# A change to a kernel

A Trainium2 kernel in raw Bass. Each change is traced through the code before it is run; then its result is given, and at the end why.

## The inputs

From the reference program:

~~~python
D_MODEL = 1024
BATCH = 1
SEQ = 512
DEPTH = 1
DEC_BATCH = 8
DEC_SEQ = 1
PAST_LEN = 4096
PAGE_SIZE = 128
MIX_WIDTH = D_MODEL
POOL_WIDTH = MIX_WIDTH // 2
POOL_GROUPS = 4
POOL_GROUP_DIM = POOL_WIDTH // POOL_GROUPS
POOL_WINDOWS = (2, 4, 8, 16)
POOL_BUF = max(POOL_WINDOWS) - 1
MLSTM_WIDTH = MIX_WIDTH - POOL_WIDTH
MLSTM_HEADS = 4
MLSTM_HEAD_DIM = MLSTM_WIDTH // MLSTM_HEADS
MLSTM_CHUNK = 64
N_MEM = 256
CA_HEADS = 4
CA_HEAD_DIM = D_MODEL // CA_HEADS
N_GROUPS = 4
EXPERTS_PER_GROUP = 4
N_EXPERTS = N_GROUPS * EXPERTS_PER_GROUP
TOP_K = 2
D_EXPERT = D_MODEL // 4
ALPHA = (2 * DEPTH) ** 0.25
BETA = (8 * DEPTH) ** -0.25
LN_EPS = 1e-5
GATE_OFF = POOL_WIDTH + 4 * MLSTM_WIDTH
IN_COLS = GATE_OFF + 2 * MLSTM_HEADS
kernel_name = "hymba_pool_mlstm_memxattn_hmoe_step"
F32 = jnp.float32
~~~

The reference program's inputs, by name, type and shape:

~~~text
x_prompt: float32 [1, 512, 1024]
x_sample: float32 [8, 1, 1024]
mem_prompt: float32 [1, 256, 1024]
cache_pool: float32 [1, 8, 15, 512]
state_mlstm_C: float32 [1, 8, 4, 128, 128]
state_mlstm_n: float32 [1, 8, 4, 128]
state_mlstm_m: float32 [1, 8, 4]
cache_mem_k: float32 [1, 8, 256, 4, 256]
cache_mem_v: float32 [1, 8, 256, 4, 256]
emb_ln_g: float32 [1024]
emb_ln_b: float32 [1024]
w_in: float32 [1, 1024, 2568]
b_i: float32 [1, 4]
b_f: float32 [1, 4]
pool_w: float32 [1, 4, 128, 128]
pool_scale: float32 [1, 512]
mlstm_norm_g: float32 [1, 512]
w_out: float32 [1, 1024, 1024]
ln1_g: float32 [1, 1024]
ln1_b: float32 [1, 1024]
ca_wq: float32 [1, 1024, 1024]
ca_wk: float32 [1, 1024, 1024]
ca_wv: float32 [1, 1024, 1024]
ca_wo: float32 [1, 1024, 1024]
ln2_g: float32 [1, 1024]
ln2_b: float32 [1, 1024]
w_gr: float32 [1, 1024, 4]
b_gr: float32 [1, 4]
w_er: float32 [1, 1024, 16]
b_er: float32 [1, 16]
w_gate: float32 [1, 16, 1024, 256]
w_up: float32 [1, 16, 1024, 256]
w_down: float32 [1, 16, 256, 1024]
ln3_g: float32 [1, 1024]
ln3_b: float32 [1, 1024]
~~~

## The kernel

This version passes the check below. Parts that the changes do not touch are left out, as marked.

~~~python
import numpy as np
import concourse.bass as bass
from concourse import mybir
from contextlib import ExitStack
F32 = mybir.dt.float32
BF16 = mybir.dt.bfloat16
U32 = mybir.dt.uint32
I32 = mybir.dt.int32
ALU = mybir.AluOpType
ACT = mybir.ActivationFunctionType
AX = mybir.AxisListType.X
D = 1024
NP_, NS = 512, 8
NTOK = NP_ + NS
TR = 128
NT = 5
SAMPLES = 3
# ... lines 18 to 21 left out
KC = D // 128
# ... lines 23 to 27 left out
NE, NG, EG = 16, 4, 4
DE = 256
C = 128
# ... lines 31 to 54 left out
LW = 3
# ... lines 56 to 59 left out
COLS = 396 + 128
# ... lines 61 to 63 left out
BIG = -3.0e38
NOROW = 4095
def rows_of(t):
    return NS if t == SAMPLES else TR
# ... lines 68 to 84 left out
        for n, lane, count, rank in PASS[p]:
# ... lines 86 to 96 left out
def layer_kernel(nc, a, o):
    (o_xp, o_xs, o_ppool, o_pC, o_pn, o_pm, o_pmk, o_pmv, o_spool, o_sC, o_sn, o_sm) = o
    ctx = ExitStack()
    with ctx:
        def sb(name, shape, dt=F32):
            return ctx.enter_context(nc.sbuf_tensor(name, shape, dt))
        def sem(name):
            return ctx.enter_context(nc.semaphore(name))
# ... lines 105 to 118 left out
        con = sb("con", [128, COLS])
# ... lines 120 to 125 left out
        smp = sb("smp", [128, 2560])
# ... lines 127 to 142 left out
        ps = [ctx.enter_context(nc.psum_tensor(f"ps{i}", [128, 512], F32)) for i in range(8)]
        RING_A, RING_D, MBANK = ps[0:3], ps[3:6], ps[6:8]
        ident = con[:, 0:128]
        invc = con[:, 256:320].rearrange("p (g c) -> p g c", g=4)
        def view(lo, n, pat=None, **kw):
# ... lines 148 to 167 left out
        memn = view(16878, 2048, "p (m d) -> p m d", m=2)
# ... lines 169 to 183 left out
        xturn = view(9376, NT * D, "p (t k q) -> p t k q", t=NT, k=KC)
        xg = view(6304, 3072, "p (s d) -> p s d", s=3)
        picks = view(6304, NT * C, "p (t c) -> p t c", t=NT)
        slots16 = con[:, 396:396 + C]
# ... lines 188 to 213 left out
        rt = smp[0:TR, 0:NT * 100].rearrange("p (t c) -> p t c", t=NT)
        lgT = smp[:, 512:512 + 2 * TR].rearrange("p (b c) -> p b c", b=2)
        Mb16 = sb("Mb16", [TR, NT, NE], BF16)
        dst = sb("dst", [TR, 2, NT], U32)
        tokg = smp[0:TR, 1024:1024 + 2 * LW * NT].rearrange("p (t k w) -> p t k w", t=NT, k=2)
        lists = smp[0:C, 1056:1056 + LW * NE].rearrange("p (e w) -> p e w", w=LW)
        list1 = smp[0:C, 1106:1106 + LW]
        flag = sb("flag", [1, 1], I32)
        turn = smp[0:1, 1001:1005]
        part3 = smp[:, 0:2 * NT].rearrange("p (t q) -> p t q", t=NT)
        mean3, square3 = smp[:, 16:16 + NT], smp[:, 24:24 + NT]
        sortc = smp[:, 2304:2304 + SORTC]
        lists2 = smp[:, 2400:2400 + LW * KCOL].rearrange("p (n w) -> p n w", w=LW)
        idx2 = smp[:, 2446:2446 + KCOL].bitcast(U32)
        chosen = smp[0:1, 2462:2462 + NSORT].bitcast(I32)
        eps = sb("eps", [128, 1])
        act_full, act_free, dve_full, dve_free = sem("act_full"), sem("act_free"), sem("dve_full"), sem("dve_free")
# ... lines 231 to 237 stand in the diff
        x3_centred, x3_scaled, last_ready, x_out, half_out = [sem(s) for s in ("x3_centred", "x3_scaled", "last_ready", "x_out", "half_out")]
        var_ready, rstd_ready = sem("var_ready"), sem("rstd_ready")
        out_done, beta_out = sem("out_done"), sem("beta_out")
        mk_out, mv_out, mask_out = sem("mk_out"), sem("mv_out"), sem("mask_out")
# ... lines 242 to 260 left out
        rt_act, rt_dve = sem("rt_act"), sem("rt_dve")
        mask_ready, dst_ready, lst_zero, lst_out, idx_in = [sem(s) for s in ("mask_ready", "dst_ready", "lst_zero", "lst_out", "idx_in")]
# ... lines 263 to 271 left out
        sortc_in, chosen_ready, idx2_ready, pick_known = [sem(s) for s in ("sortc_in", "chosen_ready", "idx2_ready", "pick_known")]
# ... lines 273 to 276 left out
        x3_in = [sem(f"x3_in{t}") for t in range(NT)]
# ... lines 278 to 314 left out
        def _(pe):
            na, nd = [0], [0]
            def bank_a():
                k = na[0]
                na[0] += 1
                if k >= 3:
                    pe.wait_ge(act_free, k - 2)
                return RING_A[k % 3]
            def bank_d():
                k = nd[0]
                nd[0] += 1
                if k >= 3:
                    pe.wait_ge(dve_free, k - 2)
                return RING_D[k % 3]
            mm = nc.tensor.matmul
# ... lines 330 to 333 left out
            def contract(out, lhs, rhs, n=KC):
                for k in range(n):
                    last = mm(out, lhs(k), rhs(k), start=(k == 0), stop=(k == n - 1))
                return last
            def project(name, cts, src=xT, groups=GRP):
                w = use_block(name)
                for ct in cts:
                    for c0, cn in groups:
                        bk = bank_a()
                        last = contract(bk[:, 0:cn], lambda k: w[:, k, ct * 128:ct * 128 + 128],
# ... lines 344 to 361 stand in the diff
                        else:
                            use_block(name)
                    last = mm(bk[:, :], memT[:, k, m * 128:m * 128 + 128], w[:, k, :], start=(k == 0), stop=(k == KC - 1))
                last.then_inc(act_full, 1)
                used[BI[name]] = (act_full, na[0])
                at["memory", name, m] = na[0]
            def transpose_cache():
                pe.wait_ge(cache_in, 16)
                bk = bank_d()
                n = NS * NPOOL
                for g in range(4):
                    last = nc.tensor.transpose(bk[:, g * n:g * n + n], cache[:, g * 128:g * 128 + 128], ident[0:n, 0:n])
                last.then_inc(dve_full, 1)
            def transpose_keys(m):
                pe.wait_ge(act_free, at["memory", "wk1", m])
                for q in range(2):
                    bk = bank_a()
                    for k in range(4):
                        last = nc.tensor.transpose(bk[:, k * 128:k * 128 + 128], mkn[:, m, (4 * q + k) * 128:(4 * q + k + 1) * 128], ident)
                    last.then_inc(act_full, 1)
            def transpose_x(t, ready, nth=None):
                pe.wait_ge(ready, t + 1 if nth is None else nth + 1)
                n = rows_of(t)
                for q in range(2):
                    bk = bank_a()
                    for k in range(4):
# ... lines 388 to 397 stand in the diff
            transpose_keys(0)
            memory_block("wv0", 1)
            transpose_keys(1)
            transpose_x(0, x0_ready)
            memory_block("wv1", 0)
            for t in (1, 2, 3):
                transpose_x(t, x0_ready)
            memory_block("wv1", 1)
            transpose_cache()
# ... lines 407 to 412 stand in the diff
                    for g in range(4):
                        k = 2 * g + j
                        last = mm(bk[32 * g:32 * g + 32, 0:cn], wg[:, 8 * k:8 * k + 32], xT[:, k, c0:c0 + cn], start=(j == 0), stop=(j == 1))
                last.then_inc(act_full, 1)
            gate_parts = na[0]
            project("q", range(1))
            pe.wait_ge(act_free, gate_parts)
            for c0, cn in GRP:
                bk = bank_a()
                mm(bk[0:36, 0:cn], con[:, 340:376], parts[:, c0:c0 + cn], start=True, stop=True).then_inc(act_full, 1)
            project("q", range(1, 4))
            project("k", range(4))
            qk_groups = na[0]
            w = use_block("v")
            for t in range(NQT):
                bk = bank_d()
                contract(bk[:, :], lambda k: xT[:, k, t * TR:t * TR + TR], lambda k: w[:, k, :]).then_inc(dve_full, 1)
            bk = bank_d()
            for k in range(KC):
                for h in range(H):
                    last = mm(bk[32 * h:32 * h + NS, 0:HD], xT[:, k, NP_:NTOK], w[:, k, h * HD:h * HD + HD], start=(k == 0), stop=(k == KC - 1))
# ... lines 434 to 443 left out
            nc.tensor.transpose(bk[0:NS, 44:48], frow[:, NP_:NTOK], ident[0:4, 0:4]).then_inc(dve_full, 1)
# ... lines 445 to 459 left out
            def scores(h):
                for t in range(NQT):
                    bk = bank_d()
                    mm(bk[:, 0:NP_ - t * TR], kT[:, h, t * TR:t * TR + TR], qT[:, h, t * TR:NP_], start=True, stop=True).then_inc(dve_full, 1)
# ... lines 464 to 528 left out
            for i, g in enumerate((2, 3, 1, 0)):
                pe.wait_ge(dif_done, i + 1)
                for c0, cn in GRP:
                    bk = bank_a()
                    mm(bk[:, 0:cn], poolw[:, g, :], uT[:, g, PADC + c0:PADC + c0 + cn], start=True, stop=True).then_inc(act_full, 1)
# ... lines 534 to 556 left out
            banks = []
            for name in WO:
                banks.append(bank_d())
                w = use_block(name)
                for k in (4, 5, 6, 2, 3, 1, 0):
                    if k == 2:
                        pe.wait_ge(act_free, na[0])
# ... lines 564 to 567 left out
            for name, bk in zip(WO, banks):
                w = wring[:, BI[name] % WR]
                mm(bk[0:TR, :], mixT[:, KC - 1, 0:TR], w[:, KC - 1, :], start=False, stop=True).then_inc(dve_full, 1)
# ... lines 571 to 591 left out
            pe.wait_ge(act_free, at["x2 rows", 2])
# ... lines 593 to 596 left out
            pe.wait_ge(act_free, na[0])
            project("wq0", range(4), groups=GRP[1:2])
            project("wq1", range(4), groups=GRP[1:2])
            pe.wait_ge(act_free, na[0])
# ... lines 601 to 607 left out
            pe.wait_ge(act_free, na[0])
# ... lines 609 to 669 left out
            def transpose_context():
                pe.wait_ge(ctx_copied, 1)
                bk = bank_a()
                for ec in range(2):
                    last = nc.tensor.transpose(bk[:, ec * 256:ec * 256 + 128], ctxs[:, ec * 128:ec * 128 + 128], ident)
                last.then_inc(act_full, 1)
                at["sample context"] = na[0]
            def router(t):
                n = rows_of(t)
                bk = bank_a()
                for j in range(2):
                    for g in range(4):
                        k = 2 * g + j
                        last = mm(bk[32 * g:32 * g + 32, 0:n], wr[:, 20 * k:20 * k + 32], xT[:, k, START[t]:START[t] + n], start=(j == 0), stop=(j == 1))
                last.then_inc(act_full, 1)
                at["router", t] = na[0]
            def router_rows(t, bk=None):
                n = rows_of(t)
                pe.wait_ge(act_free, at["router", t])
                bk = bk or bank_d()
                mm(bk[0:n, 0:20], lgT[:, t % 2, 0:n], con[:, 376:396], start=True, stop=True).then_inc(dve_full, 1)
                at.setdefault(("router rows", t), nd[0])
# ... lines 692 to 699 stand in the diff
                                  start=(i == 0), stop=(i == min(t, NT - 1)))
# ... lines 701 to 715 stand in the diff
            pe.wait_ge(act_free, contexts_early)
            WC = ("wc0", "wc1")
            rows_project(0, WC, ctxT)
            transpose_sample_scores()
            rows_project(1, WC[0:1], ctxT)
            transpose_sample_probs()
            transpose_x(0, x2_ready)
            rows_project(1, WC[1:2], ctxT, lambda: sample_context((0, 1, 2)))
            pe.wait_ge(act_free, at["x2 rows", 0])
# ... lines 725 to 728 left out
            transpose_x(1, x2_ready)
            sample_context((3, 4, 5))
            pe.wait_ge(act_free, at["x2 rows", 1])
            router(1)
            logits_bank = bank_d()
            at["router rows", 1] = nd[0]
# ... lines 735 to 738 left out
            count_choices(0)
            transpose_context()
            def samples_between():
                pe.wait_ge(act_free, at["sample context"])
                rows_samples(WC, ctxT)
            rows_project(4, WC[0:1], ctxT, samples_between)
# ... lines 745 to 771 stand in the diff
            def turn_rows(p):
                if p > 1:
                    pe.wait_ge(xgT_act, p)
                    pe.wait_ge(xgT_dve, p - 1)
                pe.wait_ge(xg_in[p % 3], 16 * -(-p // 3))
                for q in range(2):
                    for j in range(4):
                        kk = 4 * q + j
                        last = nc.tensor.transpose(ps[q][:, j * C:j * C + C], xg[:, p % 3, kk * 128:kk * 128 + 128], ident)
                    last.then_inc(xgT_full, 1)
            def columns(p):
                if len(PASS[p]) == 1:
                    return [(PASS[p][0][0] % WS, 0, C)]
# ... lines 785 to 849 left out
            for i, t in enumerate(LAST_NORM[1:]):
                pe.wait_ge(x3_in[t], 16)
                for q in range(2):
                    for c in range(2):
                        last = mm(ps[2 * i + q][:, :], ident, y_rows[:, t, c, q * 512:q * 512 + 512], start=(c == 0), stop=(c == 1))
                    last.then_inc(sum_full, 1)
        @block.sync
        def _(sp):
# ... lines 858 to 867 left out
                sp.dma_start(kvr[:, n % 3], kv_src[n].rearrange("(m p) h e -> p m (h e)", p=128)).then_inc(kv_in[n % 3], 16)
            def gate_up_load(e, n):
                s = n % WS
                sp.dma_start(gu[s][:, 0], one_expert(gate_w, e)).then_inc(gu_in[s], 16)
# ... lines 872 to 881 stand in the diff
                sp.dma_start(xn[:, t, :], xp[START[t]:START[t] + TR, :]).then_inc(x_in, 16)
            sp.dma_start(xn[0:NS, SAMPLES, :], a["x_sample"][:, 0, :]).then_inc(x_in, 16)
            sp.dma_start(gb[:, 0, :], a["emb_ln_g"].partition_broadcast(128)).then_inc(emb_in, 16)
            sp.dma_start(gb[:, 1, :], a["emb_ln_b"].partition_broadcast(128)).then_inc(emb_in, 16)
            block_load(2)
            sp.dma_start(cache, a["cache_pool"][0].rearrange("b r c -> (b r) c")).then_inc(cache_in, 16)
# ... lines 888 to 937 left out
            with sp.If(over > 0):
                sp.wait_ge(gu_full, NPASS)
                sp.wait_ge(lst_out, 16 * 2 * NT)
# ... lines 941 to 943 left out
                with sp.Fori(0, NE) as e:
# ... lines 945 to 948 left out
                    for c in range(NCH):
# ... lines 950 to 953 left out
                        sp.dma_start(list1.bitcast(U32).unsqueeze(1), lst_e[c * C:c * C + C, bass.ds(e, 1), :]).then_inc(ov_idx, 16)
                sp.wait_ge(ov_go, NE * NCH + 1)
# ... lines 956 to 960 left out
            sp.dma_start(o_xs.rearrange("b one d -> (b one) d"), y_rows[0:NS, SAMPLES, 0, :]).then_inc(x_out, 16)
# ... lines 962 to 977 left out
        def _(act):
            nf = [0]
            steps = [0]
            A = nc.scalar.activation
            def full():
                k = nf[0]
                nf[0] += 1
                act.wait_ge(act_full, k + 1)
                return RING_A[k % 3]
            def link(ins):
# ... lines 988 to 997 stand in the diff
                A(dstn[:, m, hf * 512:hf * 512 + 512], bk[:, :], ACT.Copy).then_inc(act_free, 1)
                act.wait_ge(act_free, nf[0])
                out = (o_pmk if name == "k" else o_pmv)[0, 0].rearrange("(m p) h e -> p m (h e)", p=128)
                act.dma_start(out[:, m, hf * 512:hf * 512 + 512], dstn[:, m, hf * 512:hf * 512 + 512]).then_inc(mk_out if name == "k" else mv_out, 16)
            def take_keys(m):
                for q in range(2):
                    bk = full()
                    A(mkT[:, 4 * q:4 * q + 4, m * 128:m * 128 + 128], bk[:, :].rearrange("p (k c) -> p k c", k=4), ACT.Copy).then_inc(act_free, 1)
            def take_x(t):
                n = rows_of(t)
                for q in range(2):
                    bk = full()
# ... lines 1010 to 1033 left out
            act.wait_ge(small_in, 16 * 13)
# ... lines 1035 to 1038 left out
            act.wait_ge(act_free, nf[0])
# ... lines 1040 to 1044 left out
            A(trow[:, 0:NP_], trow[:, 0:NP_], ACT.Exp, scale=-1.0).then_inc(rows_act, 1)
# ... lines 1046 to 1064 left out
            def take_og(cts):
                for ct in cts:
                    for c0, cn in GRP:
                        bk = full()
                        A(sgT[:, ct, c0:c0 + cn], bk[:, 0:cn], ACT.Exp, scale=-1.0).then_inc(act_free, 1)
            def finish_og(cts):
                act.wait_ge(act_free, nf[0])
                x = sgT[:, cts[0]:cts[1] + 1, :]
                link(A(x, x, ACT.Ln, bias=1.0))
                A(x, x, ACT.Exp, scale=-1.0).then_inc(sig_done, 1)
# ... lines 1075 to 1077 left out
            A(sg8[:, 20:24], sg8[:, 8:12], ACT.Exp, scale=-1.0).then_inc(sgate_exp, 1)
# ... lines 1079 to 1128 left out
            for n in range(NQ):
                bk = full()
                act.wait_ge(nmax_done, n + 1)
                A(Er[:, n % 4, :], bk[:, 0:NM], ACT.Exp, bias=mx4[:, n % 4:n % 4 + 1], accum_out=mx4[:, 4 + n % 4:5 + n % 4]).then_inc(act_free, 1)
# ... lines 1133 to 1141 left out
            A(Es, RING_D[(at["sample scores"] - 1) % 3][0:32, 0:NM], ACT.Exp, bias=mx4[0:32, 0:1], accum_out=mx4[0:32, 4:5]).then_inc(s_exp, 1)
            def take_router(t):
                n = rows_of(t)
                bk = full()
                if t >= 2:
                    act.wait_ge(dve_full, at["router rows", t - 2])
                A(lgT[:, t % 2, 0:n], bk[:, 0:n], ACT.Identity, bias=colv[:, 10:11]).then_inc(act_free, 1)
            def route_exp(n):
                r = rt[0:rows_of(n), n, :]
                act.wait_ge(rt_dve, 2 * n + 1)
                A(r[:, 20:24], r[:, 20:24], ACT.Exp, accum_out=r[:, 92:93]).then_inc(rt_act, 1)
                act.wait_ge(rt_dve, 2 * n + 2)
                A(r[:, 93:94], r[:, 93:94], ACT.Exp).then_inc(rt_act, 1)
# ... lines 1155 to 1161 left out
            def turn_x(t):
                n = rows_of(t)
                act.wait_ge(x2_ready, t + 1)
                A(xturn[0:n, t], xn[0:n, t, :].rearrange("p (q k) -> p k q", k=KC), ACT.Copy).then_inc(x2_turned, 1)
                act.wait_ge(x2_turned, t + 1)
                act.dma_start(x2_d[START[t]:START[t] + n, :], xturn[0:n, t].rearrange("p k q -> p (k q)")).then_inc(x2_out, 16)
# ... lines 1168 to 1174 left out
            route_exp(0)
# ... lines 1176 to 1178 left out
            route_exp(1)
            take_sample_context()
            take_sample_rows(cross_rows)
            at["cross rows"] = nf[0]
# ... lines 1183 to 1185 left out
            take_x(SAMPLES)
            route_exp(2)
            take_router(SAMPLES)
            turn_x(SAMPLES)
# ... lines 1190 to 1197 stand in the diff
                A(xgT[:, p % 3, 0:4, :], ps[0][:, :].rearrange("p (k c) -> p k c", k=4), ACT.Copy).then_inc(xgT_act, 1)
            def expert_exp(p):
                act.wait_ge(gu_full, p + 1)
                if p > 0:
                    act.wait_ge(hh_ready, p)
                A(sgm, GU[p % 2][:, 0:DE], ACT.Exp, scale=-1.0).then_inc(sgm_ready, 1)
            def expert_hidden(p):
                act.wait_ge(hT_full, p + 1)
                A(hT[:, p % 2], HT[p % 2][:, 0:2 * C].rearrange("p (f c) -> p f c", f=2), ACT.Copy).then_inc(hT_ready, 1)
            def expert_out(p):
# ... lines 1208 to 1211 left out
                A(ysb[:, p % 3, 0:512], ps[4][:, :], ACT.Copy, scale=entry(p)[:, 1:2]).then_inc(y_act, 1)
            act.wait_ge(x2_out, 16 * NT)
            for q in range(2):
                act.wait_ge(xgT_full, q + 1)
                last = A(xgT[:, 0, 4 * q:4 * q + 4, :], ps[6 + q][:, :].rearrange("p (k c) -> p k c", k=4), ACT.Copy)
# ... lines 1217 to 1233 left out
            with act.If(over > 0):
                act.wait_ge(y_full, NPASS)
                with act.Fori(0, NE * NCH) as n:
                    act.wait_ge(ov_pe, n * 4 + MULTIPLIED)
                    A(sgm, GU[0][:, 0:DE], ACT.Exp, scale=-1.0).then_inc(ov_sg, 1)
# ... lines 1239 to 1244 left out
            for i, t in enumerate(LAST_NORM):
# ... lines 1246 to 1248 left out
                A(squares[0:n, :], xn[0:n, t, :], ACT.Square, bias=mean3[0:n, t:t + 1], accum_out=square3[0:n, t:t + 1]).then_inc(x3_square, 1)
# ... lines 1250 to 1259 left out
        def _(dve):
            V = nc.vector
            nf = [0]
            steps = [0]
            def full():
                k = nf[0]
                nf[0] += 1
                dve.wait_ge(dve_full, k + 1)
                return RING_D[k % 3]
            def link(ins):
                steps[0] += 1
                ins.then_inc(dve_step, 1)
                dve.wait_ge(dve_step, steps[0])
# ... lines 1273 to 1297 left out
            dve.wait_ge(x_in, 80)
# ... lines 1299 to 1307 left out
            dve.wait_ge(con_in, 16)
# ... lines 1309 to 1335 left out
            dve.wait_ge(dve_free, nf[0])
# ... lines 1337 to 1340 left out
            V.tensor_tensor(sg8[:, 16:20], sg8[:, 24:28], sg8[:, 8:12], ALU.subtract).then_inc(sgate_dif, 1)
# ... lines 1342 to 1356 left out
            dve.wait_ge(dve_free, nf[0])
# ... lines 1358 to 1416 left out
            def pool_diff(g):
# ... lines 1418 to 1430 left out
                V.scalar_tensor_tensor(us, csum[:, g, :], 1.0 / w, us, ALU.mult, ALU.subtract).then_inc(dif_done, 1)
# ... lines 1432 to 1463 left out
            def take_logits(t):
                bk = full()
                n = rows_of(t)
                V.tensor_copy(rt[0:n, t, 0:20], bk[0:n, 0:20]).then_inc(dve_free, 1)
            def residual(t, signal, between=(), meanwhile=None):
                for q in range(2):
                    if q == 1:
                        for step in between:
                            step()
                    bk = full()
                    x = xn[:, t, q * 512:q * 512 + 512]
                    V.scalar_tensor_tensor(x, x, ALPHA, bk[:, :], ALU.mult, ALU.add).then_inc(dve_free, 1)
                    dve.wait_ge(dve_free, nf[0])
                    if q == 0:
                        statistics(t, 0)
                norm(t, signal, first_known=True, meanwhile=meanwhile)
            def residual_samples(rows, signal):
                dve.wait_ge(act_free, at[rows])
                x = xn[0:NS, SAMPLES, :]
                link(V.scalar_tensor_tensor(x, x, ALPHA, mixed_rows if rows == "mixed rows" else cross_rows, ALU.mult, ALU.add))
                norm(SAMPLES, signal)
            dve.wait_ge(gb_in, 32)
# ... lines 1486 to 1492 left out
            dve.wait_ge(dve_free, nf[0])
# ... lines 1494 to 1514 left out
            def finish_probs(n):
                dve.wait_ge(act_free, at["attend", n])
                s = n % 4
                V.reciprocal(mx4[:, 8 + s:9 + s], mx4[:, 4 + s:5 + s]).then_inc(inv_done, 1)
            def sample_scores(b):
                dve.wait_ge(kq_done, b + 1)
                V.tensor_reduce(sS[:, :, 4 * b:4 * b + 4], kvr[:, b % 3].rearrange("p m (h e) -> p m h e", h=4), AX, ALU.add).then_inc(k_used, 1)
# ... lines 1522 to 1532 left out
            for n in range(NQ):
                k = at["attend", n] - 1
                dve.wait_ge(act_full, k + 1)
                V.tensor_reduce(mx4[:, n % 4:n % 4 + 1], RING_A[k % 3][:, 0:NM], AX, ALU.max, negate=True).then_inc(nmax_done, 1)
# ... lines 1537 to 1547 left out
            def sample_softmax():
                bk = full()
                assert nf[0] == at["sample scores"]
                V.tensor_reduce(mx4[0:32, 0:1], bk[0:32, 0:NM], AX, ALU.max, negate=True).then_inc(s_nmax, 1)
                dve.wait_ge(s_exp, 1)
                V.reciprocal(mx4[0:32, 8:9], mx4[0:32, 4:5]).then_inc(dve_free, 1)
                dve.wait_ge(dve_free, nf[0])
# ... lines 1555 to 1562 left out
            def routing(n):
                rows = rows_of(n)
# ... lines 1565 to 1567 left out
            def choose(n):
                rows, r, one = routing(n)
                gmax, m1, m2, acc, first = one["gmax"], one["m1"], one["m2"], one["acc"], one["first"]
                g, e16, gx, og, o1, o2, ein = [r[:, lo:hi] for lo, hi in ((0, 4), (4, 20), (20, 24), (24, 28), (28, 32), (32, 36), (36, 40))]
                O1, O2, tmp = [r[:, lo:lo + 16].rearrange("p (g j) -> p g j", g=NG) for lo in (40, 56, 72)]
                group = og.unsqueeze(2).broadcast_to([rows, NG, EG])
                by_expert = lambda x: x.unsqueeze(1).broadcast_to([rows, NG, EG])
                rank = con[0:rows, 336:340]
                link(V.tensor_reduce(gmax, g, AX, ALU.max))
                V.tensor_scalar(gx, g, gmax, None, ALU.subtract).then_inc(rt_dve, 1)
# ... lines 1578 to 1585 left out
                link(V.scalar_tensor_tensor(ein, o1, BIG, ein, ALU.mult, ALU.add))
                link(V.tensor_reduce(m2, ein, AX, ALU.max))
                V.tensor_scalar(one["xx"], m2, m1, None, ALU.subtract).then_inc(rt_dve, 1)
                link(V.scalar_tensor_tensor(o2, ein, m2, rank, ALU.is_equal, ALU.mult))
                link(V.tensor_reduce(first, o2, AX, ALU.max))
                link(V.tensor_scalar(o2, o2, first, None, ALU.is_equal))
                V.scalar_tensor_tensor(O1, group, acc, by_expert(o1), ALU.is_equal, ALU.mult)
                link(V.scalar_tensor_tensor(O2, group, acc, by_expert(o2), ALU.is_equal, ALU.mult))
                V.tensor_tensor(Mb16[0:rows, n, :], r[:, 40:56], r[:, 56:72], ALU.add).then_inc(mask_ready, 1)
            def gates(n):
                rows, r, one = routing(n)
                pg, xx = one["pg"], one["xx"]
                g1, g2 = [tokg[0:rows, n, k, 1:2] for k in range(2)]
                dve.wait_ge(rt_act, 2 * n + 2)
                link(V.scalar_tensor_tensor(pg, xx, 1.0, pg, ALU.add, ALU.mult))
                link(V.reciprocal(g1, pg))
                link(V.tensor_tensor(g2, g1, xx, ALU.mult))
            total = sort[:, 0:NE]
            def list_rows(n):
                rows, r, one = routing(n)
# ... lines 1606 to 1618 stand in the diff
                V.tensor_copy(dst[0:rows, :, n], r[:, 89:91]).then_inc(dst_ready, 1)
            dve.wait_ge(gb_in, 64)
            def choose_now(n):
                dve.wait_ge(dve_free, nf[0])
                choose(n)
            def list_now(n):
                gates(n)
                list_rows(n)
            residual(0, x2_ready)
            sample_softmax()
# ... lines 1629 to 1643 stand in the diff
                ncol = KCOL + NSORT
                hit = sort[:, 304:304 + NE * ncol].rearrange("p (c e) -> p c e", e=NE)
                names = sort[:, 752:752 + NE * ncol].rearrange("p (c e) -> p c e", e=NE)
                kcol, row0 = sortc[:, 0:ncol], sortc[:, ncol:ncol + KCOL]
                room, mask = sortc[:, ncol + KCOL:ncol + KCOL + NSORT], sortc[:, ncol + KCOL + NSORT:SORTC]
                expert = con[:, 320:336]
                by_rank = lambda x: x.unsqueeze(1).broadcast_to([128, NE, NE])
                by_column = lambda x, n: x.unsqueeze(1).broadcast_to([128, n, NE])
                picked, many = sort[:, 1200:1200 + ncol], sort[:, 1232:1232 + NE]
                link(V.scalar_tensor_tensor(key, total, float(NE), expert, ALU.mult, ALU.add))
                link(V.tensor_tensor(key, key, mask, ALU.mult))
                link(V.tensor_tensor(above, by_rank(key), key.unsqueeze(2).broadcast_to([128, NE, NE]), ALU.is_gt))
                link(V.tensor_reduce(rank, above, AX, ALU.add))
                link(V.tensor_tensor(hit, by_column(rank, ncol), kcol.unsqueeze(2).broadcast_to([128, ncol, NE]), ALU.is_equal))
                link(V.tensor_tensor(names[:, :, :], hit, by_column(expert, ncol), ALU.mult))
                link(V.tensor_reduce(picked, names, AX, ALU.add))
# ... lines 1660 to 1662 left out
                link(V.tensor_tensor(counted, hit[:, KCOL:ncol], by_column(total, NSORT), ALU.mult))
# ... lines 1664 to 1667 left out
                V.tensor_copy(flag[0:1, 0:1], rank[0:1, 0:1]).then_inc(flag_ready, 1)
            sort_experts()
            GU = ps[2:4]
            def expert_in(p):
                dve.wait_ge(xgT_full, 2 * p + 2)
                V.tensor_copy(xgT[:, p % 3, 4:8, :], ps[1][:, :].rearrange("p (k c) -> p k c", k=4)).then_inc(xgT_dve, 1)
            def expert_hidden(p):
# ... lines 1675 to 1679 left out
                V.reciprocal(sgm, sgm).then_inc(hsteps, 1)
# ... lines 1681 to 1684 left out
            def expert_out(p):
# ... lines 1686 to 1689 left out
                V.tensor_scalar(ysb[:, p % 3, 512:D], ps[5][:, :], entry(p)[:, 1:2], None, ALU.mult).then_inc(y_dve, 1)
# ... lines 1691 to 1698 left out
            with dve.If(over > 0):
                for i in range(3):
                    dve.wait_ge(y_out[i], 16 * (NPASS // 3))
                with dve.Fori(0, NE * NCH) as n:
                    dve.wait_ge(ov_pe, n * 4 + TURNED)
                    V.tensor_copy(xgT[:, 0, 0:4, :], ps[0][:, :].rearrange("p (k c) -> p k c", k=4)).then_inc(ovs, 1)
                    V.tensor_copy(xgT[:, 0, 4:8, :], ps[1][:, :].rearrange("p (k c) -> p k c", k=4)).then_inc(ov_dve, 1)
# ... lines 1706 to 1708 left out
                    V.reciprocal(sgm, sgm).then_inc(ovs, 1)
# ... lines 1710 to 1714 left out
                    V.tensor_copy(hT[:, 0], ps[6][:, 0:2 * C].rearrange("p (f c) -> p f c", f=2)).then_inc(ov_dve, 1)
                    dve.wait_ge(ov_pe, n * 4 + DONE)
                    V.tensor_scalar(ysb[:, 0, 0:512], ps[4][:, :], list1[:, 1:2], None, ALU.mult).then_inc(ovs, 1)
                    V.tensor_scalar(ysb[:, 0, 512:D], ps[5][:, :], list1[:, 1:2], None, ALU.mult).then_inc(ov_dve, 1)
                    dve.wait_ge(ov_out, n * 16 + 16)
            dve.wait_ge(gb_in, 96)
            dve.wait_ge(xa_ready, NT)
            for i, t in enumerate(LAST_NORM):
# ... lines 1723 to 1728 left out
                for q in range(2):
                    lo, hi = q * 512, q * 512 + 512
# ... lines 1731 to 1735 left out
                    V.tensor_tensor_reduce(out=x[:, lo:hi], in0=x[:, lo:hi], in1=total_q, scale=1.0, scalar=0.0,
                                           op0=ALU.add, op1=ALU.add, accum_out=part3[0:n, t, q:q + 1]).then_inc(row_parts, 1)
# ... lines 1738 to 1742 left out
                V.reciprocal(r, r).then_inc(x3_rstd, 1)
                if i in (0, NT - 1):
                    dve.wait_ge(x3_centred, i + 1)
                    dve.wait_ge(x3_rstd, i + 1)
                    for lo, hi in ((0, D),) if i == 0 else ((0, 512), (512, D)):
                        V.scalar_tensor_tensor(centred[:, lo:hi], centred[:, lo:hi], r, gb[0:n, 1, lo:hi], ALU.mult, ALU.add).then_inc(last_ready, 1)
        @block.gpsimd
        def _(pool):
            G = nc.gpsimd
            steps = [0]
            def link(ins):
                steps[0] += 1
                ins.then_inc(pool_step, 1)
                pool.wait_ge(pool_step, steps[0])
# ... lines 1757 to 1762 left out
            col = lambda ap: ap.rearrange("(c one) -> c one", one=1)
            pool.dma_start(colv[0:4, 8:9], col(a["b_i"][0])).then_inc(small_in, 16)
            pool.dma_start(colv[32:36, 9:10], col(a["b_f"][0])).then_inc(small_in, 16)
            pool.dma_start(colv[0:4, 10:11], col(a["b_gr"][0])).then_inc(small_in, 16)
            pool.dma_start(colv[4:20, 10:11], col(a["b_er"][0])).then_inc(small_in, 16)
            for g in range(4):
                pool.dma_start(colv[:, g:g + 1], col(a["pool_scale"][0, g * 128:g * 128 + 128])).then_inc(small_in, 16)
                pool.dma_start(colv[:, 4 + g:5 + g], col(a["mlstm_norm_g"][0, g * 128:g * 128 + 128])).then_inc(small_in, 16)
# ... lines 1771 to 1787 left out
            pool.dma_start(poolw[:, :, :], a["pool_w"][0].rearrange("g c e -> c g e")).then_inc(small_in, 16)
# ... lines 1789 to 1794 left out
            for w in (0, 2):
                G.iota(tokz[:, :, :, w].bitcast(I32), pattern=[[0, R // 128], [0, NE]], base=NOROW, channel_multiplier=0).then_inc(memset_done, 1)
# ... lines 1797 to 1871 left out
            def norm_vectors(gname, bname):
                pool.dma_start(gb[:, 0, :], a[gname][0].partition_broadcast(128)).then_inc(gb_in, 16)
                pool.dma_start(gb[:, 1, :], a[bname][0].partition_broadcast(128)).then_inc(gb_in, 16)
# ... lines 1875 to 1888 left out
            pool.wait_ge(x1_ready, NT)
# ... lines 1890 to 1893 left out
            pool.dma_start(sortc, a["consts"][:, SORT0:SORT0 + SORTC]).then_inc(sortc_in, 16)
            pool.dma_start(sq2_d, qs2).then_inc(sq2_out, 16)
            for b in range(NS):
# ... lines 1897 to 1899 left out
                G.tensor_tensor(x, x, qb[:, b % 4:b % 4 + 1].broadcast_to([128, 2, D]), ALU.mult).then_inc(kq_done, 1)
# ... lines 1901 to 1903 left out
            for w, second in ((0, 0), (2, NTOK)):
                G.iota(tokg[:, 0:SAMPLES, :, w].bitcast(I32), pattern=[[TR, SAMPLES], [second, 2]], base=0, channel_multiplier=1).then_inc(tok_ready, 1)
                for t in (SAMPLES, 4):
                    G.iota(tokg[:, t, :, w].bitcast(I32), pattern=[[second, 2]], base=START[t], channel_multiplier=1).then_inc(tok_ready, 1)
            pool.wait_ge(tok_ready, 6)
            def scatter_lists(n):
                pool.wait_ge(dst_ready, n + 1)
                m = rows_of(n)
                for k in range(2):
                    pool.indirect_dma_start(out=lst_d, out_offset=bass.IndirectOffsetOnAxis(ap=dst[0:m, k, n:n + 1], axis=0),
                                            in_=tokg[0:m, n, k, :].bitcast(U32), in_offset=None).then_inc(lst_out, 16)
            for t in range(3):
# ... lines 1916 to 1924 stand in the diff
            def list_load(p):
                i = p - NFULL
                pool.indirect_dma_start(out=lists2[:, i, :].bitcast(U32), out_offset=None, in_=lst_d,
                                        in_offset=bass.IndirectOffsetOnAxis(ap=idx2[:, i:i + 1], axis=0)).then_inc(lists_in[p % 3], 16)
# ... lines 1929 to 1940 left out
            pool.wait_ge(x2_out, 16 * NT)
# ... lines 1942 to 1995 left out
~~~

## The check

Each version is built for the chip and then run in the instruction-level simulator with its race detector on. The run must end, and the outputs must be finite and agree with the reference within bounds. A version can fail by a data race, a semaphore race, a deadlock, NaN or inf, wrong values, a read of memory that it has not written, or a refusal by the build. The simulator fills memory that was never written with NaN and refuses most reads of bytes that still belong to an earlier tile.

## Change 1, to the kernel above

~~~diff
--- before.py
+++ after.py
@@ -231,7 +231,7 @@
         dve_step, act_step, pool_step = sem("dve_step"), sem("act_step"), sem("pool_step")
         mem_in = [sem(f"mem_in{m}") for m in range(2)]
         wk_in = [sem(f"wk_in{q}") for q in range(3)]
-        con_in, x_in, gb_in, small_in, cache_in = [sem(s) for s in ("con_in", "x_in", "gb_in", "small_in", "cache_in")]
+        ident_in, con_in, x_in, gb_in, small_in, cache_in = [sem(s) for s in ("ident_in", "con_in", "x_in", "gb_in", "small_in", "cache_in")]
         wgr_in, st_in, emb_in = sem("wgr_in"), sem("st_in"), sem("emb_in")
         blk_in = [sem(f"blk_in{i}") for i in range(WR)]
         x0_ready, x1_ready, x2_ready, rows_out = sem("x0_ready"), sem("x1_ready"), sem("x2_ready"), sem("rows_out")
@@ -344,18 +344,19 @@
                                         lambda k: src[:, k, c0:c0 + cn])
                         last.then_inc(act_full, 1)
                 used[BI[name]] = (act_full, na[0])
-            pe.wait_ge(con_in, 16)
-            for m in range(2):
+            pe.wait_ge(ident_in, 16)
+            def turn_memory(m, banks):
                 pe.wait_ge(mem_in[m], 16)
                 for q in range(2):
-                    bk = bank_a() if q == 0 else bank_d()
                     for k in range(4):
-                        last = nc.tensor.transpose(bk[:, k * 128:k * 128 + 128], memn[:, m, (4 * q + k) * 128:(4 * q + k + 1) * 128], ident)
+                        last = nc.tensor.transpose(banks[q][:, k * 128:k * 128 + 128], memn[:, m, (4 * q + k) * 128:(4 * q + k + 1) * 128], ident)
                     last.then_inc(act_full if q == 0 else dve_full, 1)
-            def memory_block(name, m):
+            def memory_block(name, m, between=None):
                 w = wring[:, 0] if name == "wk0" else use_block(name)
                 bk = bank_a()
                 for k in range(KC):
+                    if k == 5 and between:
+                        between()
                     if name == "wk0" and m == 0 and k % 2 == 0:
                         if k < 6:
                             pe.wait_ge(wk_in[k // 2], 16)
@@ -388,10 +389,14 @@
                         last = nc.tensor.transpose(bk[:, k * n:k * n + n], xn[0:n, t, (4 * q + k) * 128:(4 * q + k + 1) * 128], ident[0:n, 0:n])
                     last.then_inc(act_full, 1)
                 at["x2 rows", t] = na[0]
-            for m in range(2):
-                pe.wait_ge(act_free, m + 1)
-                pe.wait_ge(dve_free, m + 1)
-                memory_block("wk0", m)
+            turn_memory(0, (bank_a(), bank_d()))
+            second = (bank_a(), bank_d())
+            pe.wait_ge(act_free, 1)
+            pe.wait_ge(dve_free, 1)
+            memory_block("wk0", 0, lambda: turn_memory(1, second))
+            pe.wait_ge(act_free, 2)
+            pe.wait_ge(dve_free, 2)
+            memory_block("wk0", 1)
             for m in range(2):
                 memory_block("wk1", m)
             memory_block("wv0", 0)
@@ -407,6 +412,7 @@
             transpose_x(4, x0_ready)
             pe.wait_ge(act_free, na[0])
             pe.wait_ge(wgr_in, 48)
+            pe.wait_ge(con_in, 16)
             for c0, cn in GRP:
                 bk = bank_a()
                 for j in range(2):
@@ -692,8 +698,8 @@
             def count_choices(n):
                 pe.wait_ge(mask_ready, n + 1)
                 bk = bank_d()
-                for t in range(n, n + (2 if n == NT - 1 else 1)):
-                    m = rows_of(min(t, NT - 1))
+                for t in range(n, NT + 1 if n == SAMPLES else n + 1):
+                    m = TR
                     for i in range(min(t + 1, NT)):
                         ni = rows_of(i)
                         last = mm(bk[0:m, t * NE:t * NE + NE], (trib if i == t else onesb)[0:ni, 0:m], Mb16[0:ni, i, :],
@@ -701,15 +707,18 @@
                 last.then_inc(dve_full, 1)
             def pick_rows(t):
                 n = rows_of(t)
-                pe.wait_ge(dst_ready, t + 1)
+                pe.wait_ge(pick_known, {0: 1, 1: 2, 2: 3, 4: 4, SAMPLES: 5}[t])
                 pe.wait_ge(x2_turned, t + 1)
                 for q in range(2):
                     if t == 0:
                         mm(ps[6 + q][:, :], ident, con[:, 128:129].broadcast_to([128, 512]), start=True, stop=False)
                     for j in range(4):
-                        last = mm(ps[6 + q][:, j * C:j * C + C], xturn[0:n, t, 4 * q + j, :], picks[0:n, t, :], start=False, stop=(t == NT - 1 and j == 3))
-                    if t == NT - 1:
+                        last = mm(ps[6 + q][:, j * C:j * C + C], xturn[0:n, t, 4 * q + j, :], picks[0:n, t, :], start=False, stop=(t == SAMPLES and j == 3))
+                    if t == SAMPLES:
                         last.then_inc(xgT_full, 1)
+            def spare():
+                pe.wait_ge(act_free, na[0] - 2)
+                return RING_A[na[0] % 3]
             def keep_running(bank, n):
                 for _ in range(n):
                     mm(bank[:, 0:336], ident, con[:, 0:336], start=True, stop=True)
@@ -745,27 +754,30 @@
             transpose_x(2, x2_ready)
             pe.wait_ge(act_free, at["x2 rows", 2])
             router(2)
-            count_choices(1)
             router_rows(2)
             rows_project(4, WC[1:2], ctxT, lambda: transpose_x(SAMPLES, x2_ready))
             for name in WC:
                 used[BI[name]] = (dve_full, nd[0])
             pe.wait_ge(act_free, na[0])
             router(SAMPLES)
+            count_choices(1)
+            pick_rows(0)
             router_rows(SAMPLES)
             count_choices(2)
-            pick_rows(0)
-            pick_rows(1)
+            keep_running(spare(), 2)
             transpose_x(4, x2_ready)
+            keep_running(spare(), 2)
             pe.wait_ge(act_free, na[0])
             router(4)
+            keep_running(spare(), 1)
             router_rows(4)
+            pick_rows(1)
             pick_rows(2)
-            count_choices(3)
-            keep_running(RING_A[na[0] % 3], 5)
-            count_choices(4)
-            pick_rows(3)
+            keep_running(spare(), 4)
+            count_choices(SAMPLES)
+            keep_running(spare(), 3)
             pick_rows(4)
+            pick_rows(SAMPLES)
             pe.wait_ge(dve_free, nd[0])
             pe.wait_ge(act_free, na[0])
             GU, YB, HT = ps[2:4], ps[4:6], ps[6:8]
@@ -872,10 +884,12 @@
                 sp.dma_start(gu[s][:, 1], one_expert(up_w, e)).then_inc(gu_in[s], 16)
             def down_load(e, n):
                 sp.dma_start(dn[n % WS], one_expert(down_w, e)).then_inc(dn_in[n % WS], 16)
-            for m in range(2):
+            def memory_load(m):
                 sp.dma_start(memn[:, m, :], a["mem_prompt"][0, m * 128:m * 128 + 128, :]).then_inc(mem_in[m], 16)
+            memory_load(0)
             for q in range(4):
                 sp.dma_start(wring[:, 0, 2 * q:2 * q + 2, :], BLOCKS[0][1][:, 2 * q:2 * q + 2, :]).then_inc(wk_in[q] if q < 3 else blk_in[0], 16)
+            memory_load(1)
             block_load(1)
             xp = a["x_prompt"][0]
             for t in PROMPT:
@@ -988,10 +1002,11 @@
                 steps[0] += 1
                 ins.then_inc(act_step, 1)
                 act.wait_ge(act_step, steps[0])
-            act.dma_start(con[:, :], a["consts"][:, 0:COLS]).then_inc(con_in, 16)
+            act.dma_start(ident, a["consts"][:, 0:128]).then_inc(ident_in, 16)
             for m in range(2):
                 bk = full()
                 A(memT[:, 0:4, m * 128:m * 128 + 128], bk[:, :].rearrange("p (k c) -> p k c", k=4), ACT.Copy).then_inc(act_free, 1)
+            act.dma_start(con[:, 128:COLS], a["consts"][:, 128:COLS]).then_inc(con_in, 16)
             def take_memory(name, hf, m):
                 dstn = mkn if name == "k" else mv
                 bk = full()
@@ -1190,8 +1205,12 @@
             take_x(4)
             take_router(4)
             turn_x(4)
-            route_exp(3)
-            route_exp(4)
+            act.wait_ge(rt_dve, 2 * SAMPLES + 1)
+            for t in (SAMPLES, 4):
+                last = A(rt[:, t, 96:100], rt[:, t, 20:24], ACT.Exp, accum_out=rt[:, t, 92:93])
+            last.then_inc(rt_act, 1)
+            act.wait_ge(rt_dve, 2 * SAMPLES + 2)
+            A(rt[:, SAMPLES:NT, 93:94], rt[:, SAMPLES:NT, 93:94], ACT.Exp).then_inc(rt_act, 1)
             GU, HT = ps[2:4], ps[6:8]
             def expert_in(p):
                 act.wait_ge(xgT_full, 2 * p + 1)
@@ -1606,13 +1625,10 @@
                 bk = full()
                 tmp = r[:, 72:88]
                 last = V.scalar_tensor_tensor(tmp, bk[0:rows, n * NE:(n + 1) * NE], float(NE), con[0:rows, 320:336], ALU.mult, ALU.add)
-                if n == NT - 1:
-                    last = V.tensor_copy(total, bk[:, NT * NE:(NT + 1) * NE])
                 last.then_inc(dve_free, 1)
-                V.tensor_tensor(r[:, 95:96], r[:, 40:41], r[:, 56:57], ALU.add).then_inc(pick_known, 1)
+                link(V.tensor_tensor(r[:, 95:96], r[:, 40:41], r[:, 56:57], ALU.add))
                 dve.wait_ge(dve_free, nf[0])
-                dve.wait_ge(pick_known, n + 1)
-                V.tensor_scalar(picks[0:rows, n, :], slots16[0:rows, :], tmp[:, 0:1], r[:, 95:96], ALU.is_equal, ALU.mult)
+                V.tensor_scalar(picks[0:rows, n, :], slots16[0:rows, :], tmp[:, 0:1], r[:, 95:96], ALU.is_equal, ALU.mult).then_inc(pick_known, 1)
                 both = r[:, 40:72].rearrange("p (k e) -> p k e", k=2)
                 link(V.tensor_tensor(both, both, tmp.unsqueeze(1).broadcast_to([rows, 2, NE]), ALU.mult))
                 link(V.tensor_reduce(r[:, 89:91], both, AX, ALU.add))
@@ -1629,15 +1645,70 @@
             residual(1, x2_ready, between=(take_sample_probs,))
             residual(2, x2_ready, between=(lambda: take_logits(0), lambda: choose_now(0), lambda: take_logits(1), lambda: choose_now(1)))
             list_now(0)
-            residual(4, x2_ready, between=(lambda: residual_samples("cross rows", x2_ready), lambda: list_now(1),
-                                           lambda: take_logits(2), lambda: choose_now(2)), meanwhile=lambda: gates(2))
+            V.memset(rt[:, SAMPLES, :], 0.0)
+            residual(4, x2_ready, between=(lambda: residual_samples("cross rows", x2_ready), lambda: take_logits(2), lambda: choose_now(2)),
+                     meanwhile=lambda: gates(1))
+            list_rows(1)
             take_logits(SAMPLES)
-            list_rows(2)
-            choose_now(SAMPLES)
+            list_now(2)
             take_logits(4)
-            choose_now(4)
-            list_now(SAMPLES)
-            list_now(4)
+            dve.wait_ge(dve_free, nf[0])
+            def choose_last():
+                r = rt[:, SAMPLES:NT, :]
+                col = lambda i: r[:, :, i]
+                wide = lambda i: r[:, :, i:i + 1].broadcast_to([TR, 2, EG])
+                gmax, m1, acc, xx, first = 88, 89, 91, 93, 94
+                g, gx, og, o1, o2, ein = [r[:, :, lo:hi] for lo, hi in ((0, 4), (20, 24), (24, 28), (28, 32), (32, 36), (36, 40))]
+                e16, O1, O2, tmp = [r[:, :, lo:lo + 16].rearrange("p t (g j) -> p t g j", g=NG) for lo in (4, 40, 56, 72)]
+                group = og.unsqueeze(3).broadcast_to([TR, 2, NG, EG])
+                by_expert = lambda x: x.unsqueeze(2).broadcast_to([TR, 2, NG, EG])
+                rank = con[:, 336:340].unsqueeze(1).broadcast_to([TR, 2, EG])
+                link(V.tensor_reduce(col(gmax), g, AX, ALU.max))
+                V.tensor_tensor(gx, g, wide(gmax), ALU.subtract).then_inc(rt_dve, 1)
+                dve.wait_ge(rt_dve, 2 * SAMPLES + 1)
+                link(V.scalar_tensor_tensor(og, gx, 0.0, rank, ALU.is_equal, ALU.mult))
+                link(V.tensor_reduce(col(acc), og, AX, ALU.max))
+                link(V.tensor_tensor(og, og, wide(acc), ALU.is_equal))
+                link(V.tensor_tensor(tmp, group, e16, ALU.mult))
+                link(V.tensor_reduce(ein, tmp.rearrange("p t g j -> p t j g"), AX, ALU.add))
+                link(V.tensor_reduce(col(m1), ein, AX, ALU.max))
+                link(V.tensor_tensor(ein, ein, wide(m1), ALU.subtract))
+                link(V.scalar_tensor_tensor(o1, ein, 0.0, rank, ALU.is_equal, ALU.mult))
+                link(V.tensor_reduce(col(first), o1, AX, ALU.max))
+                link(V.tensor_tensor(o1, o1, wide(first), ALU.is_equal))
+                link(V.scalar_tensor_tensor(ein, o1, BIG, ein, ALU.mult, ALU.add))
+                link(V.tensor_reduce(col(acc), ein, AX, ALU.max))
+                V.tensor_copy(col(xx), col(acc)).then_inc(rt_dve, 1)
+                link(V.tensor_tensor(o2, ein, wide(acc), ALU.is_equal))
+                link(V.tensor_tensor(o2, o2, rank, ALU.mult))
+                link(V.tensor_reduce(col(first), o2, AX, ALU.max))
+                link(V.tensor_tensor(o2, o2, wide(first), ALU.is_equal))
+                V.tensor_tensor(O1, group, by_expert(o1), ALU.mult)
+                link(V.tensor_tensor(O2, group, by_expert(o2), ALU.mult))
+                V.tensor_tensor(Mb16[:, SAMPLES:NT, :], r[:, :, 40:56], r[:, :, 56:72], ALU.add).then_inc(mask_ready, 1)
+            def list_last():
+                r = rt[:, SAMPLES:NT, :]
+                pg, xx = r[:, :, 92:93], r[:, :, 93:94]
+                g1, g2 = [tokg[:, SAMPLES:NT, k, 1:2] for k in range(2)]
+                tmp = r[:, :, 72:88]
+                dve.wait_ge(rt_act, 2 * SAMPLES + 2)
+                link(V.scalar_tensor_tensor(pg, xx, 1.0, pg, ALU.add, ALU.mult))
+                link(V.reciprocal(g1, pg))
+                V.tensor_tensor(g2, g1, xx, ALU.mult)
+                link(V.tensor_tensor(r[:, :, 95:96], r[:, :, 40:41], r[:, :, 56:57], ALU.add))
+                bk = full()
+                link(V.scalar_tensor_tensor(tmp, bk[:, SAMPLES * NE:NT * NE].rearrange("p (t e) -> p t e", t=2), float(NE),
+                                            con[:, 320:336].unsqueeze(1).broadcast_to([TR, 2, NE]), ALU.mult, ALU.add))
+                V.tensor_scalar(picks[:, 4, :], slots16, tmp[:, 1, 0:1], r[:, 1, 95:96], ALU.is_equal, ALU.mult).then_inc(pick_known, 1)
+                V.tensor_scalar(picks[0:NS, SAMPLES, :], slots16[0:NS, :], tmp[0:NS, 0, 0:1], r[0:NS, 0, 95:96], ALU.is_equal, ALU.mult).then_inc(pick_known, 1)
+                V.tensor_copy(total, bk[:, NT * NE:(NT + 1) * NE]).then_inc(dve_free, 1)
+                dve.wait_ge(dve_free, nf[0])
+                both = r[:, :, 40:72].rearrange("p t (k e) -> p t k e", k=2)
+                link(V.tensor_tensor(both, both, tmp.unsqueeze(2).broadcast_to([TR, 2, 2, NE]), ALU.mult))
+                link(V.tensor_reduce(r[:, :, 89:91], both, AX, ALU.add))
+                V.tensor_copy(dst[:, :, SAMPLES:NT], r[:, :, 89:91].rearrange("p t k -> p k t")).then_inc(dst_ready, 2)
+            choose_last()
+            list_last()
             def sort_experts():
                 dve.wait_ge(sortc_in, 16)
                 key, above, rank = sort[:, 16:32], sort[:, 32:288].rearrange("p (e f) -> p e f", f=NE), sort[:, 288:304]
@@ -1916,9 +1987,8 @@
                 norm_rstd(t)
             scatter_lists(0)
             norm_rstd(SAMPLES)
-            scatter_lists(1)
             norm_rstd(4)
-            for n in range(2, NT):
+            for n in range(1, NT):
                 scatter_lists(n)
             pool.wait_ge(lst_out, 16 * 2 * NT)
             pool.dma_start(lists.bitcast(U32), lst_e[0:C, :, :]).then_inc(idx_in, 16)
~~~

### Trace

1. Inventory, in diff order.
- New semaphore `ident_in`.
- PE start: waits `ident_in`; memory transposes become `turn_memory(m, banks)`, with m=1 run inside `memory_block("wk0", 0)` at k=5.
- `con_in` wait moved to before the gate matmuls.
- `count_choices`: m is always TR; the last call covers t=3,4,5.
- `pick_rows`: waits `pick_known`; SAMPLES comes last. New `spare()`.
- PE tail reordered.
- SP: `mem_in[1]` load placed after the four wk0 pieces.
- ACT: `con` split into two DMAs; `route_exp(3)`, `route_exp(4)` merged.
- `list_rows`: `total` copy removed, `pick_known` moved onto the `picks` write.
- DVE: memset of `rt[:, SAMPLES, :]`, new `choose_last`, `list_last`, `dst_ready` +2.
- Pool: `scatter_lists(1)` moved after `norm_rstd(4)`.

2. Start-up banks. `turn_memory(0, (bank_a(), bank_d()))` takes A0=ps[0], D0=ps[3]. `second` takes A1=ps[1], D1=ps[4]. `memory_block` takes A2=ps[2]. Is the count on `act_full` still in bank order? Increments arrive as A0 (1), A1 (2, at k=5), then A2 (3). ACT's `full()` reads ps[0] at 1, ps[1] at 2, ps[2] at 3. It matches. The open accumulation in ps[2] is not disturbed by transposes into ps[1] and ps[4], because a start clears only its own bank.

3. `memT`. The m=0 block reads columns 0:128 after `act_free` 1 and `dve_free` 1. ACT and DVE then write columns 128:256 for m=1 while PE reads the others: disjoint bytes. Block m=1 waits for 2 and 2. `memn[:, 1]` is guarded by `mem_in[1]`. That load sits behind wk0 on SP but waits for nothing on PE, so no cycle follows.

4. The split of `con`. Who reads `con[:, 128:]` before it lands? PE's first printed reader, `con[:, 340:376]`, follows the new `pe.wait_ge(con_in, 16)`, and so do the later ones; earlier transposes use `ident` alone, behind `ident_in`. DVE has its own `dve.wait_ge(con_in, 16)`. ACT issues the second DMA after two `full()` trips, needing `act_full` 2, which needs `dve_free` 1. DVE's first copies lie in left-out lines, apparently before the `x_in` and `con_in` waits. Nothing printed shows a cycle.

5. D ring at the tail. PE: wc0 of tile 4, `router_rows(2)`, wc1 of tile 4, count 1, router rows 3, count 2, router rows 4, count SAMPLES. DVE: `residual(4)` q=0, `take_logits(2)`, q=1, `list_rows(1)`, `take_logits(SAMPLES)`, `list_now(2)`, `take_logits(4)`, `list_last`. Entry for entry they agree, and each frees exactly once: `list_last` increments `dve_free` only on the `total` copy, after its other reads of the bank.

6. Could the reorder deadlock? `count_choices(1)` needs `mask_ready` 2, given during `residual(2)`. `pick_rows(0)` needs `pick_known` 1, from `list_now(0)`, before `residual(4)`. `router_rows(SAMPLES)` needs ACT's `take_router(SAMPLES)`, after `route_exp(2)`, which needs `choose_now(2)`; that needs only `router_rows(2)`, already issued. `pick_rows(2)` needs 3, from `list_now(2)`, whose count 2 is earlier on PE. `count_choices(SAMPLES)` needs `mask_ready` 4: three chooses plus `choose_last`. Then `pick_rows(4)` waits 4 and SAMPLES 5, in the order in which `list_last` writes them. On Pool, `scatter_lists(1)` ahead of `norm_rstd(4)` would have waited for a list now made after `residual(4)`; the hunk removes that position. No cycle is left.

7. `spare()`. It waits `act_free >= na-2` and returns bank na%3. That bank's last owner is index na-3, freed when `act_free` reaches na-2. The same condition guards `bank_a`. The next owner writes it later on PE, whose matmuls complete in program order by the Trainium skill's TensorE page. ACT reads at most the two other ring banks meanwhile. Closed.

8. Counts matmuls. For t=3: i=0..3, with K=8 at i=3 and `trib[0:8, 0:128]`; t=4: i=0..4; t=5: i=0..4 all `onesb`, stop at i=4. Columns 48:96 on 128 partitions are all written, so `list_last` reads no stale PSUM at 48:80, nor `total` at 80:96. Rows 8:128 of `Mb16` slot 3 are never read, since ni=8.

9. `rt` slot 3 on 128 rows. Who writes rows 8:128? `V.memset(rt[:, SAMPLES, :], 0.0)`, ahead of `take_logits(SAMPLES)` on the in-order VectorE, with many waited steps between. Zero logits give finite picks, denominators and slots. The memset reaches `smp` columns 300:400 earlier than old writes to slot 3; whether another view holds those columns then lies in left-out lines. Printed views begin at 512 or end by 32.

10. ACT against DVE in `choose_last`. `rt_dve` goes 6 to 7 on `gx`, and ACT then reads 20:24, writing 96:100 and 92. DVE meanwhile only reads 20:24 and writes 24:40, 72:88, 88, 89, 91, 94. Column 93 is written by DVE before `rt_dve` 8, then replaced by ACT's exp. `rt_act` is 6 + 1 + 1 = 8, which `list_last` awaits. Only the second of the paired Exps increments; ScalarE is strict FIFO by the skill, so it covers the first.

11. Arithmetic. `og` becomes one-hot at the maximum rank; `ein` is the chosen group's logits; `ein - m1` is zero at the top; after adding BIG the maximum is m2-m1, copied to `xx`. exp gives the ratio, pg=(1+xx)*sum, g1=1/pg, g2=g1*xx: the old formula. Every dependent pair is joined by `link`, except O1 before O2, whose completion the O2 link covers.

12. Operand legality. `tensor_tensor` operands have at most three free dims (t, g, j), which fits `s3s3d3_tt`. Each `scalar_tensor_tensor` keeps two free dims. All start at partition 0; only one PSUM input each.

13. `picks`, `dst`. In `list_rows` column 95 is linked and `tmp` is guarded by `dve_free`; `pick_known` now signals the finished write. `then_inc(dst_ready, 2)` takes 3 to 5, meeting waits 4 and 5 after one write of both slots. The skill's overview says compute semaphores increment by 1; whether a step of 2 is refused is not shown. Earlier scatters read other `dst` columns.

14. Weighing. No printed line shows a race, cycle or unwritten read. The riskiest new access is the 128-row read of sample slot 3, closed by the memset and by m=TR in `count_choices`. Residual doubt sits with unseen `smp` aliases and the increment of 2. The forecast is a pass.

Verdict before the run: it passes the check (chance of passing: 77 in 100).

### Result

The version passed the check. It also gave the right result on a Trainium2 chip.

## Why change 1 passed

A near version failed with a data race:

~~~text
RaceCondition: Single-core race (core 0)
WRITE(smp) without proper synchronization with prior op READ(smp) which is DVE instruction #520, but this WRITE is only synchronized with DVE instructions through #519.
Prior Instruction I-4880 : DVE TensorScalarPtr wait:S[rt_dve]>=7 out=[dt.float32@smp_set+324:[[2560, 128], [100, 2], [1, 4]]] in=[dt.float32@smp_set+320:[[2560, 128], [100, 2], [1, 4]], 0, dt.float32@con_set+336:[[524, 128], [0, 2], [1, 4]]] op0=AluOpType.is_equal reverse0=False op1=AluOpType.mult reverse1=False apply_transpose=False is_tensor_scalar_addr=False is_scalar_tensor_tensor=True is_tensor_tensor_scan=False negate_second_output=False  update:S[dve_step]++1
[cut]
~~~

From that version to this one:

~~~diff
--- before.py
+++ after.py
@@ -1208,5 +1208,5 @@
             act.wait_ge(rt_dve, 2 * SAMPLES + 1)
             for t in (SAMPLES, 4):
-                last = A(rt[:, t, 20:24], rt[:, t, 20:24], ACT.Exp, accum_out=rt[:, t, 92:93])
+                last = A(rt[:, t, 96:100], rt[:, t, 20:24], ACT.Exp, accum_out=rt[:, t, 92:93])
             last.then_inc(rt_act, 1)
             act.wait_ge(rt_dve, 2 * SAMPLES + 2)
~~~

The place most likely to break is the moment `rt_dve` reaches 7. `choose_last` writes `gx` (columns 20:24 of sample slot 3 and slot 4) with that increment. Then two engines proceed on it: ACT waits for `2 * SAMPLES + 1` = 7 and runs its Exps, while DVE waits for the same 7 and reads `gx` again in `V.scalar_tensor_tensor(og, gx, 0.0, rank, ALU.is_equal, ALU.mult)`. Nothing orders that read before ACT's write.

The line that keeps it right is `A(rt[:, t, 96:100], rt[:, t, 20:24], ACT.Exp, ...)`: both engines now only read 20:24, and the Exp's output goes to 96:100, which no printed DVE line reads. The near version wrote its output over 20:24.

The message fits: DVE #520 waits `S[rt_dve]>=7`, reads `smp_set+320` (slot 3, column 20) and writes +324 (`og`); the write is ordered only through #519, likely the `gx` subtract. The writer's name is cut; the one differing line makes it likely ACT's in-place Exp. The rule, from the message: a write must be ordered after a prior read on another engine. Had the Exp landed first, 0 would have become 1 and the `is_equal` test would miss it; this was not run on a chip.

In the kernel before, `route_exp` also wrote in place; the DVE lines after its `gx` are left out.

The trace in hindsight. The forecast was right, and step 10 decided it: ACT reads 20:24, "writing 96:100 and 92", while DVE reads 20:24.

False details. Step 10: DVE "meanwhile" writes "88"; `gmax` is linked before `gx`, so before 7. Its list of writes also leaves out 40:72, where `O1` and `O2` go. Step 11: "Every dependent pair is joined by link"; `gx` to `og` is joined by `dve.wait_ge(rt_dve, 2 * SAMPLES + 1)`. Step 6: choose_now(2) "needs only router_rows(2)"; `residual_samples` runs ahead of it and waits on `act_free` for the cross rows, and the first half of `residual(4)` runs ahead of both and waits on `dve_full`.

Steps 4 and 9 rested partly on left-out lines. The pass, simulator and chip, settles the doubts of steps 13 and 14 for this kernel: the increment of 2 is accepted, and no `smp` alias harmed it.

To carry over. When an activation on another engine is released by the semaphore of a value that its producer engine goes on reading, check that its output is not written over that value.
